# A change to a kernel

A Trainium2 kernel in raw Bass. Each change is traced through the code before it is run; then its result is given, and at the end why.

## The inputs

From the reference program:

~~~python
D_MODEL = 1024
BATCH = 1
SEQ = 512
DEPTH = 1
D_MIX = D_MODEL
EPS = 1e-6
ROPE_THETA = 10000.0
MLA_HEADS = 8
MLA_QK_NOPE = 64
MLA_QK_ROPE = 32
MLA_QK_DIM = MLA_QK_NOPE + MLA_QK_ROPE
MLA_V_DIM = 64
MLA_Q_RANK = 256
MLA_KV_RANK = 128
MLA_WIDTH = MLA_HEADS * MLA_V_DIM
ATTN_BLOCK = 128
RET_HEADS = 8
RET_HEAD_DIM = 64
RET_WIDTH = RET_HEADS * RET_HEAD_DIM
RET_CHUNK = 128
IN_SPLITS = (
    MLA_Q_RANK,
    MLA_KV_RANK,
    MLA_QK_ROPE,
    RET_WIDTH, RET_WIDTH, RET_WIDTH, RET_WIDTH,
)
IN_COLS = sum(IN_SPLITS)
PEER_HEADS = 8
PEER_N_KEYS = 128
PEER_N_EXPERTS = PEER_N_KEYS * PEER_N_KEYS
PEER_KEY_DIM = 256
PEER_HALF = PEER_KEY_DIM // 2
PEER_TOPK = 16
PEER_TOKEN_BLOCK = 128
DEPTH_2 = 2
N_MIXERS = 4
NORM_EPS = 1e-6
HEAD_DIM = 64
NEG_INF = -1e30
POOL_WINDOWS = (2, 4, 8, 16)
POOL_GROUP = D_MODEL // len(POOL_WINDOWS)
DIFF_HEADS = D_MODEL // (2 * HEAD_DIM)
DIFF_SUBLN_EPS = 1e-5
Q_BLOCK = 128
LRU_WIDTH = D_MODEL
LRU_BLOCKS = D_MODEL // HEAD_DIM
def setup_inputs(seed=0):
    out = dict(first_inputs(seed))
    for name, value in second_inputs(seed + 1).items():
        if name != "x":
            out[name + "_2"] = value
    return out
def setup_inputs(seed=0):
    import zlib
    import numpy as np
    out = dict(_drawn_inputs(seed))
    spreads = {}
    factors = {'g_q_norm': 8.0,
     'g_kv_norm': 3.652,
     'g_ret_norm': 11.146,
     'diff_lam_q1_2': 3.364,
     'ffn_conv_b_2': 4.471,
     'g_norm2': 4.142,
     'diff_lam_k2_2': 2.808}
    for name, (base, spread) in spreads.items():
        noise = np.random.default_rng([zlib.crc32(name.encode()), seed]).standard_normal(out[name].shape)
        drawn = base * np.exp(spread * noise) if base else spread * noise
        out[name] = jnp.asarray(drawn.astype(out[name].dtype))
    for name, factor in factors.items():
        out[name] = (out[name] * factor).astype(out[name].dtype)
    return out
~~~

## The kernel

This version passes the check below. Parts that the changes do not touch are left out, as marked.

~~~python
from contextlib import ExitStack
import numpy as np
import concourse.bass as bass
from concourse import mybir
F32 = mybir.dt.float32
F32R = mybir.dt.float32r
I32 = mybir.dt.int32
U32 = mybir.dt.uint32
ACT = mybir.ActivationFunctionType
ALU = mybir.AluOpType
AX = mybir.AxisListType.X
P = 128
D, T = 1024, 512
KT, TT = D // P, T // P
EPS = 1e-6
ROPE_THETA = 10000.0
MLA_H, NOPE, ROPE, MLA_V, Q_RANK = 8, 64, 32, 64, 256
MLA_QK = NOPE + ROPE
RET_H, RET_D = 8, 64
PEER_H, PEER_KEYS, TOPK = 8, 128, 16
N_EXP = PEER_KEYS * PEER_KEYS
DIFF_H, HD = 8, 64
SUBLN_EPS = 1e-5
LAM_INIT = float(0.8 - 0.6 * np.exp(-0.3))
D_FF = 2816
FT = D_FF // P
# ... lines 27 to 30 left out
CHUNK, STAGES, SLOTS = 2048, 2, 4
C_LAT, C_KV, C_RQK, C_RG, C_RV = 0, 1, 2, 6, 8
C_UQ, C_UKV, C_OUT, C_QUERY, C_PEER = 10, 11, 12, 16, 24
# ... lines 34 to 36 left out
C_QKV = C_FFN1 + 2 * FT
C_WO = C_QKV + 12
# ... lines 39 to 47 left out
ONES, IDENT, SWAP64, SWAP96, BLOCKMEAN, CAUSAL, IOTA = range(7)
NTAB = 7
TB = 32
SP = 128
TD = T - SP
SLOT_GROUPS = P // SP
ROUNDS = PEER_H * TOPK // SLOT_GROUPS
# ... lines 55 to 70 left out
def build(nc, A, O):
    out = O.get("out")
    with ExitStack() as ctx:
# ... lines 74 to 79 left out
        xT = sb("xT", [P, KT, T])
        hH = sb("hH", [P, KT, T], F32R)
        hL = sb("hL", [P, KT, T], F32R)
        stage = [sb(f"stage{i}", [P, CHUNK]) for i in range(STAGES)]
        wH = [sb(f"wH{i}", [P, CHUNK], F32R) for i in range(SLOTS)]
        wL = [sb(f"wL{i}", [P, CHUNK], F32R) for i in range(SLOTS)]
        vec = sb("vec", [P, NVEC])
        tab = sb("tab", [P, NTAB, P])
        mod = sb("mod", [P, 48])
        gain1 = sb("gain1", [P, KT])
        gain2 = sb("gain2", [P, KT])
        small = sb("small", [P, 16])
        scr = sb("scr", [P, 9, T])
# ... lines 93 to 98 left out
        sc = small[:, 8:8 + KT]
        ps = ctx.enter_context(nc.psum_tensor("ps", [P, 8, T], F32))
        def col(name, i=0, n=1):
            o, m = VEC[name]
            assert i + n <= m
            return vec[:, o + i:o + i + n]
        with ExitStack() as s1:
            ada = [sb(f"ada{i}", [P, CHUNK], scope=s1) for i in range(4)]
            ada_sum1 = sb("ada_sum1", [P, CHUNK], scope=s1)
# ... lines 108 to 162 left out
        both = tab[:, IDENT, :] if SLOT_GROUPS == 1 else sinkv[:, 0:SP]
        PAD = 8
# ... lines 165 to 182 left out
        ld_const = sem("ld_const")
        ld_x = sem("ld_x")
        ld_ada = [sem(f"ld_ada{i}") for i in range(4)]
# ... lines 186 to 189 left out
        s_ada = sems("ada", "silu", "exp", "summed", "cols", "mod")
        s_norm = sems("norm", "diag", "spread", "sq", "sum", "rec", "root", "xr", "t", "hi", "lo")
        NORMS = (("norm1", KT, 1), ("normq", 2, 1), ("normkv", 1, 1), ("norm2", KT, 1), ("final1", KT, 0),
# ... lines 193 to 199 stand in the diff
            for t in range(TT):
                m = pe.matmul(ps[:, bank + t, 0:weights.shape[1]], sq[:, t * P:(t + 1) * P], weights, start=first,
                              stop=last)
            return m
        FOLDED = ("ffn0", "mix1", "ffn1")
        def norm_out(k):
            return scr[:, (7, 8, 0, 1)[k % 4], :]
        def norm_bank(name):
            return 3 if name in ("mix1", "ffn1") else 0 if name in ("final1", "final2") else 7
        def n_at(name, what):
            at = 0
            for n, tiles, split in NORMS:
                if n == name:
                    return at
                if n == "mix0" and what in ("sq", "sum"):
                    continue
                if what in ("rec", "root"):
                    at += 1
# ... lines 218 to 224 stand in the diff
        s_turn = sems("turn", "proj", "copied", "perm", "roped")
        s_rp = sems("rproj", "proj", "gate", "value")
        s_rt = sems("ret", "scores", "decayed", "y", "ycopied", "ld0", "ld1", "ld2", "ld3")
        s_rn = sems("retn", "mean", "cent", "sq", "var", "rec", "root", "scaled", "spread", "gexp", "gated", "yn", "hi", "lo")
        s_mr = sems("mrope", "proj", "copied", "perm", "roped", "kr")
        s_mk = sems("mkv", "k", "kcopied", "v", "vcopied")
        s_ma = sems("mla", "scores", "negmax", "exp", "probs", "trans", "pt", "o", "hi", "lo")
        s_wo = sems("wout", "proj", "added")
        s_q = sems("query", "keys", "proj", "copied", "scores", "scopied", "top", "negbest", "gexp", "chosen",
# ... lines 234 to 241 left out
        s_f = sems("ffn", "proj", "conv", "gelu", "act", "hi", "lo", "o", "added")
# ... lines 243 to 249 left out
        def load(sp, c, src, c0=None):
            k = c if c0 is None else c0
            n = src.shape[-1]
            if k >= STAGES:
                sp.wait_ge(w_split, c - (STAGES - 1))
            sp.dma_start(stage[k % STAGES][:, 0:n], src).then_inc(ld_stage[k % STAGES], 16)
# ... lines 256 to 280 left out
        def split_hi_at(act, k):
            if k < C_END:
                split_hi(act, k, chunk_len(k))
        def split_lo_at(dve, k):
            if k < C_END:
                split_lo(dve, k, chunk_len(k))
        def three(pe, dst, lh, ll, rh, rl, first, last, begins=False):
            m = pe.matmul(dst, lh, rl, start=first, stop=False)
            if begins:
                m.then_inc(w_begun, 1)
            pe.matmul(dst, ll, rh, start=False, stop=False)
            return pe.matmul(dst, lh, rh, start=False, stop=last)
        def product(pe, k, dst, cols, nkt, width, rH, rL, done, begins, arriving=None):
            wh = wH[k % SLOTS][:, 0:nkt * width].rearrange("p (k n) -> p k n", k=nkt)
            wl = wL[k % SLOTS][:, 0:nkt * width].rearrange("p (k n) -> p k n", k=nkt)
# ... lines 296 to 317 left out
            return decay[0][0:RET_H, m * P:(m + 1) * P]
        block = ctx.enter_context(nc.Block())
# ... lines 320 to 337 stand in the diff
            load(sp, C_UKV, A["w_ukv_l"])
            for r in range(16):
# ... lines 340 to 348 stand in the diff
            sp.dma_start(posi[:, :], A["positions_l"][:, T:2 * T].broadcast_to([P, T])).then_inc(ld_const, 16)
            load(sp, C_QUERY, A["w_query_l"][0])
            load(sp, C_QUERY + 1, A["w_query_l"][1])
            sp.wait_ge(s_wo["added"], KT)
            sp.dma_start(keysT[:, :, :], A["keys_l"]).then_inc(s_q["keys"], 16)
# ... lines 354 to 411 left out
            for k in range(4):
                load(sp, C_WO + k, A["w_o_l"][k])
            ffn_loads(1, C_FFN2)
            for k in range(KT):
                sp.wait_ge(s_norm["t"], n_at("final2", "t") + k + 1)
                sp.dma_start(out[:, k, :], xT[:, k, :]).then_inc(stored, 16)
# ... lines 418 to 432 stand in the diff
                if late:
                    act.wait_ge(*late)
                    for k in range(nkt):
                        act.activation(dstH[:, k, :], src(k), ACT.Identity,
                                       scale=col(NORM_GAIN[name], k)).then_inc(s["hi"], 1)
                if squared:
                    squared()
                act.wait_ge(s["rec"], n_at(name, "rec") + 1)
                of, to = (colr[:, 1, :], colr[:, 2, :]) if name in COLUMN else (scr[:, 4, :], scr[:, 3, :])
                act.activation(to, of, ACT.Sqrt).then_inc(s["root"], 1)
                for c in beside:
                    split_hi_at(act, c)
                if mod_at:
                    act.wait_ge(s_ada["mod"], mod_at)
                if name in FOLDED:
                    return
                if name in NORM_GAIN:
                    for k in range(nkt if dstH is not None else 0):
                        act.wait_ge(s["t"], n_at(name, "t") + k + 1)
                        act.activation(dstH[:, k, :], norm_out(k), ACT.Copy).then_inc(s["hi"], 1)
# ... lines 453 to 474 stand in the diff
                act.dma_start(decay4[h % 4], A["decays"][h]).then_inc(s_rt[f"ld{h % 4}"], 16)
            act.wait_ge(s_norm["lo"], n_at("norm1", "lo") + KT)
# ... lines 477 to 550 left out
            for u in range(MLA_H * TT):
# ... lines 552 to 555 left out
                act.activation(scr[:, u % 2, 0:n], ps[:, u % 2, 0:n], ACT.Exp, bias=stats[:, 1, u:u + 1],
                               scale=MLA_QK ** -0.5, accum_out=stats[:, 2, u:u + 1]).then_inc(s_ma["exp"], 1)
                if u >= 2:
                    mla_pt(u - 2)
# ... lines 560 to 570 stand in the diff
                    act.wait_ge(s_q["top"], t - 1)
                act.activation(sc_k[t % 2][:, :, :], ps[:, 2 + t % 2, :].rearrange("p (a n) -> p a n", n=P),
                               ACT.Copy).then_inc(s_q["scopied"], 1)
            for t in range(16):
                if t % 2 == 0:
                    split_hi_at(act, C_QUERY + t // 2 + 2)
                act.wait_ge(s_q["proj"], t + 1)
                if t >= 2:
                    act.wait_ge(s_q["scores"], t - 1)
# ... lines 580 to 701 left out
            norm("ffn0", lambda k: xT[:, k, :], KT, dstH=hH, dstL=hL,
                 ready=(s_p["added"], 0), pairs=True)
# ... lines 704 to 706 left out
            norm("mix1", lambda k: xT[:, k, :], KT, dstH=hH, dstL=hL,
                 ready=(s_f["added"], KT * (FT - 1)))
# ... lines 709 to 731 left out
            for u in range(DIFF_H * TT):
# ... lines 733 to 735 left out
                for c in range(2):
                    act.activation(scr[:, 2 * (u % 2) + c, :], ps[:, 2 * (u % 2) + c, :], ACT.Exp,
                                   bias=dstat[:, 1, u, c:c + 1], scale=HD ** -0.5,
# ... lines 739 to 744 left out
            act.wait_ge(s_dn["sum"], 1)
            act.activation(scr[0:DIFF_H, 5, :], ps[0:DIFF_H, 1, :], ACT.Square,
                           scale=SUBLN_EPS ** 0.5).then_inc(s_dn["eps"], 1)
            act.wait_ge(s_dn["rec"], 1)
            act.activation(scr[0:DIFF_H, 1, :], scr[0:DIFF_H, 0, :], ACT.Sqrt).then_inc(s_dn["root"], 1)
# ... lines 750 to 759 stand in the diff
        @block.vector
        def _(dve):
            chain = Chain(dve, v_chain)
            def rsqrt(var, root, rec_done, root_done, n):
# ... lines 764 to 772 left out
            def diagonal(root, diag):
                dve.tensor_tensor(diag.rearrange("p (t n) -> p t n", t=TT),
                                  tab[:, IDENT, :].unsqueeze(1).broadcast_to([P, TT, P]),
                                  root.unsqueeze(2).broadcast_to([P, TT, P]), ALU.mult).then_inc(s_norm["diag"], 1)
            def column_root(name, nkt):
                s = s_norm
                dve.wait_ge(s["sum"], n_at(name, "sum") + nkt)
                chain(dve.tensor_scalar(colr[:, 0, :], ps[:, column_banks(name)[0]:column_banks(name)[0] + TT, 0],
                                        1.0 / (nkt * P), EPS,
                                        ALU.mult, ALU.add))
                dve.reciprocal(colr[:, 1, :], colr[:, 0, :]).then_inc(s["rec"], 1)
# ... lines 784 to 789 stand in the diff
                    return column_root(name, nkt)
                dve.wait_ge(s["sum"], n_at(name, "sum") + nkt)
# ... lines 792 to 798 stand in the diff
                        dve.wait_ge(s["hi"], n_at(name, "hi") + k + 1)
                        dve.scalar_tensor_tensor(dstL[:, k, :], src(k), col(NORM_GAIN[name], k), dstH[:, k, :],
# ... lines 801 to 808 stand in the diff
                if name in NORM_GAIN:
                    for k in range(nkt):
                        if dst is None and k >= 4:
                            dve.wait_ge(s["lo"], n_at(name, "lo") + k - 3)
                        dve.scalar_tensor_tensor(norm_out(k) if dst is None else dst(k), src(k),
# ... lines 814 to 831 stand in the diff
                mid = float(np.float32(two_pi - hi))
                mid = float((np.float32(mid).view(np.uint32) & np.uint32(0xFFFFF000)).view(np.float32))
                lo = float(np.float32(two_pi - hi - mid))
# ... lines 835 to 851 left out
            def rope(x, swapped, tabs, n, done):
                tmp = scr[0:n, 0, :]
# ... lines 854 to 885 stand in the diff
            split_lo_at(dve, 2)
            split_lo_at(dve, 3)
            for t in range(8):
                if t % 2 == 0:
                    split_lo_at(dve, C_RQK + t // 2 + 2)
                dve.wait_ge(s_turn["perm"], t + 1)
                rope(qk[:, t, :], ps[:, 2 + t % 2, :], lambda q: rope_r[:, q, :], P, s_turn["roped"])
                dve.wait_ge(s_turn["roped"], t + 1)
# ... lines 894 to 900 left out
            chain(dve.tensor_copy(sinkv[:, 22:24], tab[:, BLOCKMEAN, 0:P:RET_D]))
            for j in range(8):
                c, tt = j // TT, j % TT
                dve.wait_ge(s_rp["proj"], 4 + j + 1)
                dve.tensor_copy(rv[:, tt, c * 256:(c + 1) * 256], ps[:, 4 + j % 2, 0:256]).then_inc(s_rp["value"], 1)
# ... lines 906 to 914 stand in the diff
                    w = stage[r % 2][:, j * D:(j + 1) * D]
                    if k == 0:
                        op = dve.tensor_scalar(total[:, :], w, sc[:, 0:1], None, ALU.mult)
                    else:
# ... lines 919 to 925 stand in the diff
                if w >= 2:
                    dve.wait_ge(s_rt["y"], 2 * (w - 1))
                for half in range(2):
                    h = 2 * m + half
                    dve.wait_ge(s_rt["scores"], 2 * w + half + 1)
                    dve.wait_ge(s_rt[f"ld{h % 4}"], 16 * (h // 4 + 1))
                    dve.tensor_tensor(scr[:, 1 + 2 * (w % 2) + half, 0:n], ps[:, ret_bank(w, half), 0:n],
                                      decay4[h % 4][:, 0:n], ALU.mult).then_inc(s_rt["decayed"], 1)
                ada_chunk(w)
                if w in (4, 8):
                    b = w // 4 - 1
# ... lines 937 to 945 stand in the diff
                dve.wait_ge(s_rn["mean"], 2 * b + 2)
                dve.tensor_tensor(y, y, ps[:, 6 * b:6 * b + 2, :], ALU.subtract).then_inc(s_rn["cent"], 1)
            chain(dve.tensor_copy(decay[0][0:RET_H, :].rearrange("p (h n) -> p h n", n=RET_D),
                                  tab[0:RET_H, IDENT, 0:RET_H].unsqueeze(2).broadcast_to([RET_H, RET_H, RET_D])))
            for m in range(4):
                dve.wait_ge(s_rn["sq"], m // 2 + 1)
                op = dve.scalar_tensor_tensor(qk[:, m, :], qk[:, m, :], col("g_ret", m), rg[:, m, :], ALU.mult, ALU.mult)
            chain(op)
            var, recip, root, scale = (scr[0:RET_H, q, :] for q in (1, 2, 3, 4))
# ... lines 955 to 990 left out
                dve.tensor_tensor(hL[:, m, :], ps[:, 4 + m % 2, :], hH[:, m, :], ALU.subtract).then_inc(s_ma["lo"], 1)
# ... lines 992 to 1004 left out
            for k in range(4):
                split_lo_at(dve, C_OUT + k + 2)
                for j in range(2):
                    t = 2 * k + j
# ... lines 1009 to 1016 stand in the diff
                        lambda vals, masked, v, i: dve.max_index(i[:, 0:8], v[:, 0:8], vals),
                        lambda vals, masked, v, i: dve.match_replace(masked, v[:, 0:8], vals, FAR_BELOW),
# ... lines 1019 to 1048 left out
            def row_places():
                for g in range(SLOT_GROUPS):
                    at, own = slice(g * SP, (g + 1) * SP), slice(g * ROUNDS, (g + 1) * ROUNDS)
# ... lines 1052 to 1277 left out
                dve.tensor_tensor(xT[:, d, :], xT[:, d, :], ps[:, 4 + d % 4, :], ALU.add).then_inc(s["added"], 1)
# ... lines 1279 to 1343 left out
            root = scr[:, 6, :].unsqueeze(1).broadcast_to([P, 2, T])
# ... lines 1345 to 1361 left out
            for q in range(2):
                op = dve.tensor_tensor_reduce(out=sinkv[:, 0:HD], in0=lams[:, 2 * q, :], in1=lams[:, 2 * q + 1, :],
                                              scale=1.0, scalar=0.0, op0=ALU.mult, op1=ALU.add,
# ... lines 1365 to 1392 left out
            var, recip, root, scale = (scr[0:DIFF_H, q, :] for q in (2, 0, 1, 4))
# ... lines 1394 to 1402 left out
            for h in range(DIFF_H):
                dve.wait_ge(s_dn["spread"], h + 1)
                dve.scalar_tensor_tensor(dqk[:, h, :], dqk[:, h, :], col("subln"), ps[:, h % 4, :], ALU.mult,
                                         ALU.mult).then_inc(s_dn["yn"], 1)
            for k in range(4):
                split_lo_at(dve, C_WO + k + 2)
                for j in range(2):
# ... lines 1410 to 1415 stand in the diff
            dve.wait_ge(s_f["added"], f_at(1, "added") + KT * FT)
            norm("final2", lambda k: xT[:, k, :], KT, dst=lambda k: xT[:, k, :])
        @block.gpsimd
        def _(pool):
            def norm_low(name, nkt, dstH, dstL, src=None):
                for k in range(nkt):
                    pool.wait_ge(s_norm["hi"], n_at(name, "hi") + k + 1)
                    pool.tensor_tensor(dstL[:, k, :], norm_out(k) if src is None else src(k), dstH[:, k, :],
                                       ALU.subtract).then_inc(s_norm["lo"], 1)
            for m in range(4):
                pool.wait_ge(s_rn["hi"], m + 1)
                pool.tensor_tensor(hL[:, 4 + m, :], qk[:, m, :], hH[:, 4 + m, :], ALU.subtract).then_inc(s_rn["lo"], 1)
# ... lines 1428 to 1436 left out
            for h in range(DIFF_H):
                pool.wait_ge(s_dn["hi"], h + 1)
                pool.tensor_tensor(hL[:, h, :], dqk[:, h, :], hH[:, h, :], ALU.subtract).then_inc(s_dn["lo"], 1)
        @block.tensor
# ... lines 1441 to 1446 stand in the diff
                        token_sums(pe, column_banks(name)[0], scr[:, k % 2, :], tab[:, ONES, 0:1], k == 0, k == nkt - 1
                                   ).then_inc(s["sum"], 1)
                        continue
                    pe.matmul(ps[:, norm_bank(name), :], tab[:, ONES, :], scr[:, k % 2, :], start=k == 0,
                              stop=k == nkt - 1).then_inc(s["sum"], 1)
            def spread_root(name, diag, bank, n):
                pe.wait_ge(s_norm["diag"], n)
                pe.matmul(ps[:, bank, :], tab[:, ONES, :], diag, start=True, stop=True).then_inc(s_norm["spread"], 1)
            def chunk(k, i=0, per=0):
# ... lines 1456 to 1461 stand in the diff
                for f in range(n):
# ... lines 1463 to 1481 stand in the diff
                            s_turn["proj"], t == 2)
            for t in range(9):
                if t < 8:
                    if t % 2 == 0:
                        chunk(C_RQK + t // 2)
                    if t >= 2:
                        pe.wait_ge(s_turn["copied"], 4 + t - 1)
                    else:
                        pe.wait_ge(s_turn["copied"], t + 3)
                    tile(C_RQK + t // 2, t % 2, ps[:, t % 2, :], s_turn["proj"])
# ... lines 1492 to 1503 left out
                tile(C_RG + t // 2, t % 2, ps[:, t % 2, :], s_rp["proj"])
            norm("normkv", 1)
            for j in range(8):
# ... lines 1507 to 1511 left out
                wh = wH[c % SLOTS][:, :].rearrange("p (k n) -> p k n", k=KT)
                wl = wL[c % SLOTS][:, :].rearrange("p (k n) -> p k n", k=KT)
# ... lines 1514 to 1521 left out
            def ret_y(w):
# ... lines 1523 to 1526 left out
                for half in range(2):
                    h, rows = 2 * m + half, slice(half * RET_D, (half + 1) * RET_D)
                    pe.matmul(ps[rows, 4 + m % 2, J * P:T], rv[:, J, h * RET_D:(h + 1) * RET_D],
# ... lines 1530 to 1536 stand in the diff
                if w >= 2:
                    pe.wait_ge(s_rt["decayed"], 2 * (w - 1))
                for half in range(2):
                    rows = slice(half * RET_D, (half + 1) * RET_D)
                    pe.matmul(ps[:, ret_bank(w, half), 0:T - J * P], qk[rows, 4 + m, J * P:(J + 1) * P],
# ... lines 1542 to 1588 left out
            for tt in range(TT):
# ... lines 1590 to 1592 left out
                dst = ps[:, 4 + tt % 2, :].rearrange("p (h n) -> p h n", n=MLA_V)
# ... lines 1594 to 1609 left out
            def mla_out(h):
                pe.wait_ge(s_ma["pt"], TT * (h + 1))
                mm, half = h // 2, (h % 2) * MLA_V
# ... lines 1613 to 1637 left out
                tile(C_OUT + t // 2, t % 2, ps[:, t % 4, :], s_wo["proj"])
# ... lines 1639 to 1641 left out
            def key_scores(t):
                pe.wait_ge(s_q["copied"], t + 1)
                if t >= 2:
                    pe.wait_ge(s_q["scopied"], t - 1)
# ... lines 1646 to 1648 left out
                m.then_inc(s_q["scores"], 1)
            for t in range(16):
                if t % 2 == 0:
# ... lines 1652 to 1658 stand in the diff
            for k in range(KT):
                for g in range(SLOT_GROUPS):
                    dst = ps[g * SP:(g + 1) * SP, 6 + k // 4, k % 4 * P:(k % 4 + 1) * P]
                    pe.matmul(dst, hH[:, k, 0:SP].bitcast(F32), tab[:, IDENT, :], start=True, stop=False)
                    m = pe.matmul(dst, hL[:, k, 0:SP].bitcast(F32), tab[:, IDENT, :], start=False, stop=True)
# ... lines 1664 to 1713 left out
            def peer_pe(s0, i=0, first=False, last=False):
# ... lines 1715 to 1717 left out
                wh = wH[k % SLOTS][:, :].rearrange("p (m d) -> p m d", m=2)
                wl = wL[k % SLOTS][:, :].rearrange("p (m d) -> p m d", m=2)
# ... lines 1720 to 1749 left out
            for t in range(KT):
                g, e = t // 2, slice((t % 2) * P, (t % 2 + 1) * P)
                pe.wait_ge(s_p["win"], g + 1)
                if t >= 4:
                    pe.wait_ge(s_p["added"], t - 3)
                for k in range(2):
                    m = pe.matmul(ps[:, t % 4, :], wp[:, g, k, e], window(g)[:, k, :], start=k == 0, stop=k == 1)
                m.then_inc(s_p["proj"], 1)
            def ffn_pe(l, c, s0, i=0, has_a=True, has_o=True, up=None, down=None):
                s = s_f
                if has_a:
                    k = c + (max(0, 2 * s0 - 1) if up is None else up)
# ... lines 1762 to 1772 stand in the diff
                    pe.wait_ge(s["lo"], f_at(l, "lo") + s0 + 2 * i)
                    par = (s0 - 1) % 2
                    for d in range(KT):
                        if s0 > 1 or d >= 4:
                            pe.wait_ge(s["added"], f_at(l, "added") + KT * (s0 - 1) + d - 3 + 2 * KT * i)
                        cols = slice(d * P, (d + 1) * P)
# ... lines 1779 to 1801 left out
                    tile(C_QKV + t // 2, t % 2, ps[:, t % 2, :], s_turn["proj"], halves_of("mix1") if t == 0 else None)
# ... lines 1803 to 1810 left out
            for j in range(16):
# ... lines 1812 to 1816 left out
                wh = wH[c % SLOTS][:, :].rearrange("p (k n) -> p k n", k=KT)
                wl = wL[c % SLOTS][:, :].rearrange("p (k n) -> p k n", k=KT)
# ... lines 1819 to 1850 left out
            for u in range(DIFF_H * TT):
                h, qt = u // TT, u % TT
                for c in range(2):
                    if u >= 2:
                        pe.wait_ge(s_da["exp"], 2 * (u - 2) + c + 1)
                    half = slice(c * HD, (c + 1) * HD)
# ... lines 1857 to 1875 left out
            for t in range(KT):
                if t % 2 == 0:
                    chunk(C_WO + t // 2)
                if t >= 4:
                    pe.wait_ge(s_wo["added"], KT + t - 3)
                tile(C_WO + t // 2, t % 2, ps[:, 4 + t % 4, :], s_wo["proj"],
                     (lambda q: (s_dn["lo"], q + 1)) if t == 0 else None)
            norm("ffn1", KT)
            ffn_tensor(1, C_FFN2)
# ... lines 1885 to 1891 stand in the diff
    inv64 = np.float32(ROPE_THETA) ** (-np.arange(0, 64, 2, dtype=np.float32) / np.float32(64))
    inv32 = np.float32(ROPE_THETA) ** (-np.arange(0, 32, 2, dtype=np.float32) / np.float32(32))
    p = np.arange(P)
# ... lines 1895 to 1898 left out
    tables = np.zeros((P, NTAB, P), np.float32)
# ... lines 1900 to 1919 left out
def layout(inputs):
    g = {k: np.asarray(v) for k, v in inputs.items()}
    def cols(v):
# ... lines 1923 to 1990 left out
~~~

## The check

Each version is built for the chip and then run in the instruction-level simulator with its race detector on. The run must end, and the outputs must be finite and agree with the reference within bounds. A version can fail by a data race, a semaphore race, a deadlock, NaN or inf, wrong values, a read of memory that it has not written, or a refusal by the build. The simulator fills memory that was never written with NaN and refuses most reads of bytes that still belong to an earlier tile.

## Change 1, to the kernel above

~~~diff
--- before.py
+++ after.py
@@ -193,7 +193,12 @@
                  ("mix0", KT, 0), ("ffn0", KT, 1), ("mix1", KT, 1), ("ffn1", KT, 1), ("final2", KT, 0))
         NORM_GAIN = {"normq": "g_q", "normkv": "g_kv", "final1": "g_final", "mix0": "mix0", "ffn0": "ffn0",
                      "mix1": "mix1", "ffn1": "ffn1", "final2": "final"}
-        COLUMN = ("norm1", "norm2", "final2")
+        COLUMN = ('norm1', 'norm2', 'final2')
+        RUNNING = ('norm2', 'ffn1')
+        def square(k):
+            return scr[:, (5, 0, 1, 2, 3, 4, 7, 8)[k], :]
+        ADA1 = 2 * KT - 2
+        ADA_LANDED = (2, 3)
         def column_banks(name):
             return (0, 1) if name == "final2" else (4, 6)
         def token_sums(pe, bank, sq, weights, first, last):
@@ -218,7 +223,7 @@
                 elif what == "xr":
                     at += 0 if n in NORM_GAIN else tiles
                 elif what == "t":
-                    at += 0 if n in FOLDED else tiles
+                    at += tiles if n in NORM_GAIN and n not in FOLDED else 0
                 else:
                     at += tiles * split if what in ("hi", "lo") else tiles
         s_tab = sems("ropetab", "arg", "sin")
@@ -320,18 +325,23 @@
         @block.sync
         def _(sp):
             sp.dma_start(vec[:, :], A["vectors"]).then_inc(ld_const, 16)
+            sp.dma_start(tab[:, :, :], A["tables"]).then_inc(ld_const, 16)
+            sp.dma_start(xT[:, :, :], A["x_l"]).then_inc(ld_x, 16)
+            for k in range(KT - 1):
+                if k >= 4:
+                    sp.wait_ge(s_ada["summed"], 2 * (k - 3))
+                sp.dma_start(ada[k % 4][:, :], A["w_ada_l"][k]).then_inc(ld_ada[k % 4], 16)
+            sp.wait_ge(s_ada["summed"], KT)
+            for j in range(2):
+                half = slice(j * D, (j + 1) * D)
+                if j == 1:
+                    sp.wait_ge(s_ada["summed"], KT + 1)
+                sp.dma_start(ada[3][:, half], A["w_ada_l"][KT - 1][:, half]).then_inc(ld_ada[3 - 2 * j], 16)
+            for k in range(2):
+                load(sp, k, [A["w_lat0"], A["w_lat1"]][k])
             sp.dma_start(posi[:, :], A["positions_l"][:, 0:T].broadcast_to([P, T])).then_inc(ld_const, 16)
             sp.dma_start(lams[:, :, :].rearrange("p a b -> p (a b)"),
                          A["lams"].broadcast_to([P, 4 * HD])).then_inc(ld_const, 16)
-            sp.dma_start(tab[:, :, :], A["tables"]).then_inc(ld_const, 16)
-            for k in range(KT):
-                if k == 4:
-                    sp.dma_start(xT[:, :, :], A["x_l"]).then_inc(ld_x, 16)
-                if k >= 4:
-                    sp.wait_ge(s_ada["summed"], k - 3)
-                sp.dma_start(ada[k % 4][:, :], A["w_ada_l"][k]).then_inc(ld_ada[k % 4], 16)
-            for k in range(2):
-                load(sp, k, [A["w_lat0"], A["w_lat1"]][k])
             for k in range(8):
                 load(sp, 2 + k, A["w_ret_l"][k])
             load(sp, C_UQ, A["w_uq_l"])
@@ -340,9 +350,9 @@
                 if r < 2:
                     sp.wait_ge(w_split, C_UQ + r + 1)
                 else:
-                    sp.wait_ge(s_ada["summed"], KT + 2 * (r - 1))
+                    sp.wait_ge(s_ada["summed"], ADA1 + 2 * (r - 1))
                 sp.dma_start(stage[r % 2][:, :], A["w_ada_l"][KT + r]).then_inc(ld_ada[r % 2], 16)
-            sp.wait_ge(s_ada["summed"], KT + 32)
+            sp.wait_ge(s_ada["summed"], ADA1 + 32)
             for k in range(4):
                 load(sp, C_OUT + k, A["w_out_l"][k])
             sp.wait_ge(s_tab["arg"], 3)
@@ -418,15 +428,16 @@
             sp.wait_ge(stored, 16 * KT)
         @block.scalar
         def _(act):
-            def norm(name, src, nkt, gains=None, shifts=None, dstH=None, dstL=None, ready=None, mod_at=None,
-                     late=None, pairs=False, squared=None, beside=()):
+            def norm(name, src, nkt, shifts=None, dstH=None, dstL=None, ready=None, mod_at=None,
+                     late=None, pairs=False, squares=True, squared=None, beside=()):
                 s = s_norm
-                for k in range(nkt):
+                for k in range(nkt if squares else 0):
                     if ready:
                         act.wait_ge(ready[0], ready[1] + (k // 2 * 2 + 2 if pairs else k + 1))
-                    if k >= 2:
+                    if k >= 2 and name not in RUNNING:
                         act.wait_ge(s["sum"], n_at(name, "sum") + k - 1)
-                    act.activation(scr[:, k % 2, :], src(k), ACT.Square).then_inc(s["sq"], 1)
+                    act.activation(square(k) if name in RUNNING else scr[:, k % 2, :], src(k),
+                                   ACT.Square).then_inc(s["sq"], 1)
                     if name in FOLDED and not late:
                         act.activation(dstH[:, k, :], src(k), ACT.Identity,
                                        scale=col(NORM_GAIN[name], k)).then_inc(s["hi"], 1)
@@ -453,22 +464,17 @@
                     return
                 for k in range(nkt):
                     act.wait_ge(s["xr"], n_at(name, "xr") + k + 1)
-                    if k >= 2:
-                        act.wait_ge(s["lo"], n_at(name, "lo") + k - 1)
-                    d = scr[:, 7 + k % 2, :]
-                    act.activation(d, scr[:, k % 2, :], ACT.Identity, scale=gains(k),
-                                   bias=shifts(k)).then_inc(s["t"], 1)
-                    act.wait_ge(s["t"], n_at(name, "t") + k + 1)
-                    act.activation(dstH[:, k, :], d, ACT.Copy).then_inc(s["hi"], 1)
+                    act.activation(dstH[:, k, :], square(k), ACT.Identity, bias=shifts(k)).then_inc(s["hi"], 1)
             def rope_tables(n, tabs):
                 for q in range(2):
                     act.wait_ge(s_tab["arg"], 2 * n + q + 1)
                     act.activation(tabs(q), tabs(q), ACT.Sin).then_inc(s_tab["sin"], 1)
-            act.wait_ge(ld_const, 64)
+            act.wait_ge(ld_const, 32)
             act.activation(sc1[:, :], col("c", 0, 8), ACT.Exp, scale=-1.0).then_inc(s_ada["exp"], 1)
             act.wait_ge(ld_x, 16)
-            norm("norm1", lambda k: xT[:, k, :], KT, lambda k: gain1[:, k:k + 1], lambda k: mod[:, k:k + 1],
-                 dstH=hH, dstL=hL, mod_at=2, beside=(0, 1))
+            norm("norm1", lambda k: xT[:, k, :], KT, lambda k: mod[:, k:k + 1],
+                 dstH=hH, dstL=hL, mod_at=3, beside=(0,))
+            split_hi_at(act, 1)
             def load_decay(h):
                 if h >= 4:
                     act.wait_ge(s_rt["decayed"], 2 * TT * (h // 2 - 1))
@@ -560,11 +566,18 @@
             mla_pt(MLA_H * TT - 2)
             mla_pt(MLA_H * TT - 1)
             mla_hi(MLA_H // 2 - 1)
-            for k in range(4):
-                split_hi_at(act, C_OUT + k + 2)
-            norm("norm2", lambda k: xT[:, k, :], KT, lambda k: gain2[:, k:k + 1], lambda k: mod[:, 24 + k:25 + k],
+            def out_squares(name, c, at):
+                split_hi_at(act, c + 2)
+                split_hi_at(act, c + 3)
+                for k in range(KT):
+                    act.wait_ge(s_wo["added"], at + k + 1)
+                    act.activation(square(k), xT[:, k, :], ACT.Square).then_inc(s_norm["sq"], 1)
+                    if k in (0, 2):
+                        split_hi_at(act, c + 4 + k // 2)
+            out_squares("norm2", C_OUT, 0)
+            norm("norm2", lambda k: xT[:, k, :], KT, lambda k: mod[:, 24 + k:25 + k],
                  dstH=hH, dstL=hL,
-                 ready=(s_wo["added"], 0), mod_at=4)
+                 squares=False, mod_at=5)
             def keys_copy(t):
                 act.wait_ge(s_q["scores"], t + 1)
                 if t >= 2:
@@ -750,10 +763,9 @@
             for h in range(DIFF_H):
                 act.wait_ge(s_dn["yn"], h + 1)
                 act.activation(hH[:, h, :], dqk[:, h, :], ACT.Copy).then_inc(s_dn["hi"], 1)
-            for k in range(4):
-                split_hi_at(act, C_WO + k + 2)
+            out_squares("ffn1", C_WO, KT)
             norm("ffn1", lambda k: xT[:, k, :], KT, dstH=hH, dstL=hL,
-                 ready=(s_wo["added"], KT), late=(s_wo["added"], 2 * KT))
+                 squares=False, late=(s_wo["added"], 2 * KT))
             ffn_scalar(1, C_FFN2)
             norm("final2", lambda k: xT[:, k, :], KT,
                  ready=(s_f["added"], f_at(1, "added") + KT * (FT - 1)))
@@ -784,6 +796,11 @@
                 dve.wait_ge(s["root"], n_at(name, "root") + 1)
                 refine(colr[:, 0, :], colr[:, 2, :], colr[:, 3, :], colr[:, 4, :])
                 diagonal(colr[:, 4, :], scr[:, 6, :])
+            def running_sum(name, k):
+                dve.wait_ge(s_norm["sq"], n_at(name, "sq") + k + 1)
+                if k >= 2:
+                    dve.wait_ge(s_norm["sum"], n_at(name, "sum") + k - 1)
+                dve.tensor_tensor(square(0), square(0), square(k), ALU.add).then_inc(s_norm["sum"], 1)
             def norm_root(name, nkt):
                 s = s_norm
                 if name in COLUMN:
@@ -792,7 +809,7 @@
                 chain(dve.tensor_scalar(scr[:, 2, :], ps[:, norm_bank(name), :], 1.0 / (nkt * P), EPS, ALU.mult,
                                         ALU.add))
                 rsqrt(scr[:, 2, :], scr[:, 6, :], s["rec"], s["root"], n_at(name, "root") + 1)
-            def norm(name, src, nkt, dst=None, dstL=None, dstH=None, rooted=False):
+            def norm(name, src, nkt, dst=None, dstL=None, dstH=None, gains=None, shifts=None):
                 s = s_norm
                 if name in FOLDED:
                     for k in range(nkt):
@@ -801,8 +818,7 @@
                                                  ALU.mult, ALU.subtract).then_inc(s["lo"], 1)
                     norm_root(name, nkt)
                     return
-                if not rooted:
-                    norm_root(name, nkt)
+                norm_root(name, nkt)
                 root = ps[:, column_banks(name)[1], :] if name in COLUMN else scr[:, 6, :]
                 if name in COLUMN:
                     dve.wait_ge(s["spread"], {"norm1": 1, "norm2": 2, "final2": 5}[name])
@@ -814,18 +830,24 @@
                                                  col(NORM_GAIN[name], k), root, ALU.mult,
                                                  ALU.mult).then_inc(s["t"], 1)
                     return
+                scale_rows(name, src, range(nkt), gains, dstL, dstH, shifts)
+            def scale_row(name, src, k, gains):
+                root = ps[:, column_banks(name)[1], :]
+                dve.scalar_tensor_tensor(square(k), src(k), gains(k), root, ALU.mult, ALU.mult).then_inc(s_norm["xr"], 1)
+            def scale_rows(name, src, ks, gains, dstL, dstH, shifts, done=0):
                 def low(k):
-                    dve.wait_ge(s["hi"], n_at(name, "hi") + k + 1)
-                    dve.tensor_tensor(dstL[:, k, :], scr[:, 7 + k % 2, :], dstH[:, k, :],
-                                      ALU.subtract).then_inc(s["lo"], 1)
-                for k in range(nkt):
-                    if k >= 2:
-                        dve.wait_ge(s["t"], n_at(name, "t") + k - 1)
-                    dve.tensor_tensor(scr[:, k % 2, :], src(k), root, ALU.mult).then_inc(s["xr"], 1)
-                    if dst is None and k >= 1:
+                    dve.wait_ge(s_norm["hi"], n_at(name, "hi") + k + 1)
+                    dve.scalar_tensor_tensor(dstL[:, k, :], square(k), shifts(k), dstH[:, k, :], ALU.add,
+                                             ALU.subtract).then_inc(s_norm["lo"], 1)
+                for k in ks:
+                    if k + done < len(ks):
+                        scale_row(name, src, k + done, gains)
+                    if k + done >= 1 and done == 0:
                         low(k - 1)
-                if dst is None:
-                    low(nkt - 1)
+                    if done:
+                        low(k)
+                if not done:
+                    low(ks[-1])
             def rope_args(n, tabs, positions, inv, temps=(5, 6), parts=(0, 1)):
                 two_pi = 2.0 * np.pi
                 hi = float(np.float32(6.28125))
@@ -854,32 +876,56 @@
                 chain(dve.tensor_tensor(tmp, swapped, tabs(1)[0:n], ALU.mult))
                 chain(dve.tensor_tensor(x, x, tabs(0)[0:n], ALU.mult))
                 dve.tensor_tensor(x, x, tmp, ALU.add).then_inc(done, 1)
-            dve.wait_ge(ld_const, 64)
+            dve.wait_ge(ld_const, 32)
             dve.wait_ge(s_ada["exp"], 1)
             chain(dve.tensor_scalar(sc1[:, :], sc1[:, :], 1.0, None, ALU.add))
             chain(dve.reciprocal(sc1[:, :], sc1[:, :]))
             dve.tensor_tensor(sc[:, :], sc1[:, :], col("c", 0, 8), ALU.mult).then_inc(s_ada["silu"], 1)
             dve.wait_ge(s_ada["silu"], 1)
-            for k in range(KT):
-                dve.wait_ge(ld_ada[k % 4], 16 * (k // 4 + 1))
-                if k == 0:
-                    op = dve.tensor_scalar(ada_sum1[:, :], ada[0][:, :], sc[:, 0:1], None, ALU.mult)
-                else:
-                    op = dve.scalar_tensor_tensor(ada_sum1[:, :], ada[k % 4][:, :], sc[:, k:k + 1], ada_sum1[:, :],
-                                                  ALU.mult, ALU.add)
-                op.then_inc(s_ada["summed"], 1)
-                dve.wait_ge(s_ada["summed"], k + 1)
-            norm_root("norm1", KT)
-            split_lo_at(dve, 0)
-            dve.wait_ge(s_ada["cols"], 1)
-            dve.tensor_tensor(mod[:, 0:16], ps[:, 0, 0:16], col("b_ada", 0, 16), ALU.add).then_inc(s_ada["mod"], 1)
-            dve.wait_ge(s_ada["mod"], 1)
             def gain(g, scale, name):
                 chain(dve.tensor_scalar(g[:, :], scale, 1.0, None, ALU.add))
                 dve.tensor_tensor(g[:, :], g[:, :], col(name, 0, 8), ALU.mult).then_inc(s_ada["mod"], 1)
-            gain(gain1, mod[:, 8:16], "g_norm1")
-            norm("norm1", lambda k: xT[:, k, :], KT, dstL=hL, dstH=hH, rooted=True)
+            def ada_part(k, total, n, first):
+                w = ada[k // 2 % 4][:, k % 2 * D:(k % 2 + 1) * D]
+                if first:
+                    op = dve.tensor_scalar(total, w, sc[:, k % KT:k % KT + 1], None, ALU.mult)
+                else:
+                    op = dve.scalar_tensor_tensor(total, w, sc[:, k % KT:k % KT + 1], total, ALU.mult, ALU.add)
+                op.then_inc(s_ada["summed"], 1)
+                dve.wait_ge(s_ada["summed"], n)
+            for k in range(KT):
+                if k % 2 == 0:
+                    dve.wait_ge(ld_ada[k // 2], 16)
+                ada_part(k, ada_sum1[:, D:2 * D], k + 1, k == 0)
+            for k in range(2, KT):
+                if k < KT - 1 and k % 2 == 0:
+                    dve.wait_ge(ld_ada[k // 2], 32)
+                if k == KT - 1:
+                    dve.wait_ge(ld_ada[1], 48)
+                ada_part(KT + k, ada_sum1[:, 0:D], KT + k - 1, k == 2)
+                if k == 2:
+                    norm_root("norm1", KT)
+                if k == 3:
+                    dve.wait_ge(s_ada["cols"], 1)
+                    dve.tensor_tensor(mod[:, 8:16], ps[:, 0, 8:16], col("b_ada", 8, 8), ALU.add).then_inc(s_ada["mod"], 1)
+                    dve.wait_ge(s_ada["mod"], 1)
+                    gain(gain1, mod[:, 8:16], "g_norm1")
+                if k == 5:
+                    dve.wait_ge(s_ada["cols"], 2)
+                    chain(dve.tensor_tensor(mod[:, 0:8], ps[:, 0, 16:24], col("b_ada", 0, 8), ALU.add))
+                    chain(dve.tensor_tensor(mod[:, 0:8], mod[:, 0:8], ps[:, 0, 24:32], ALU.add))
+            norm1 = ("norm1", lambda k: xT[:, k, :])
+            dve.wait_ge(s_ada["mod"], 2)
+            dve.wait_ge(s_norm["spread"], 1)
+            for k in range(2):
+                scale_row(*norm1, k, lambda k: gain1[:, k:k + 1])
+            dve.wait_ge(s_ada["cols"], 3)
+            dve.tensor_tensor(mod[:, 0:8], ps[:, 0, 0:8], mod[:, 0:8], ALU.add).then_inc(s_ada["mod"], 1)
+            split_lo_at(dve, 0)
+            dve.wait_ge(s_ada["mod"], 3)
+            scale_rows(*norm1, range(KT), lambda k: gain1[:, k:k + 1], hL, hH, lambda k: mod[:, k:k + 1], done=2)
             split_lo_at(dve, 1)
+            dve.wait_ge(ld_const, 64)
             dve.wait_ge(s_norm["lo"], n_at("norm1", "lo") + KT)
             rope_args(0, lambda q: rope_r[:, q, :], posi[:, :], col("inv64"))
             rope_sign(0, lambda q: rope_r[:, q, :], col("sign64"))
@@ -906,9 +952,9 @@
             split_lo_at(dve, C_RV + 2)
             split_lo_at(dve, C_RV + 3)
             def ada_chunk(r):
-                dve.wait_ge(ld_ada[r % 2], 16 * (KT // 4 + r // 2 + 1))
+                dve.wait_ge(ld_ada[r % 2], 16 * (ADA_LANDED[r % 2] + r // 2 + 1))
                 if r % 4 == 0 and r >= 8:
-                    dve.wait_ge(s_ada["cols"], r // 4)
+                    dve.wait_ge(s_ada["cols"], r // 4 + 2)
                 total = ada_sum[r // 4 % 2]
                 for j in range(2):
                     k = 2 * (r % 4) + j
@@ -919,7 +965,7 @@
                         op = dve.scalar_tensor_tensor(total[:, :], w, sc[:, k:k + 1], total[:, :], ALU.mult,
                                                       ALU.add)
                     op.then_inc(s_ada["summed"], 1)
-                    dve.wait_ge(s_ada["summed"], KT + 2 * r + j + 1)
+                    dve.wait_ge(s_ada["summed"], ADA1 + 2 * r + j + 1)
             for w in range(RET_H // 2 * TT):
                 m, J = w // TT, w % TT
                 n = T - P * J
@@ -937,9 +983,9 @@
                     dve.wait_ge(s_rn["gexp"], b + 1)
                     dve.tensor_tensor(rg[:, 2 * b:2 * b + 2, :], rg[:, 2 * b:2 * b + 2, :], gate,
                                       ALU.mult).then_inc(s_rn["gated"], 1)
-            dve.wait_ge(s_ada["cols"], 5)
+            dve.wait_ge(s_ada["cols"], 7)
             dve.tensor_tensor(mod[:, 16:48], ps[:, 3, 16:48], col("b_ada", 16, 32), ALU.add).then_inc(s_ada["mod"], 1)
-            dve.wait_ge(s_ada["mod"], 3)
+            dve.wait_ge(s_ada["mod"], 4)
             gain(gain2, mod[:, 32:40], "g_norm2")
             for b in range(2):
                 y = qk[:, 2 * b:2 * b + 2, :]
@@ -1009,8 +1055,12 @@
                     dve.wait_ge(s_wo["proj"], t + 1)
                     dve.scalar_tensor_tensor(xT[:, t, :], ps[:, t % 4, :], mod[:, 16 + t:17 + t], xT[:, t, :],
                                              ALU.mult, ALU.add).then_inc(s_wo["added"], 1)
+                    if t >= 2:
+                        running_sum("norm2", t - 1)
+            running_sum("norm2", KT - 1)
             dve.wait_ge(s_wo["added"], KT)
-            norm("norm2", lambda k: xT[:, k, :], KT, dstL=hL, dstH=hH)
+            norm("norm2", lambda k: xT[:, k, :], KT, dstL=hL, dstH=hH, gains=lambda k: gain2[:, k:k + 1],
+                 shifts=lambda k: mod[:, 24 + k:25 + k])
             def top16(rows):
                 for q, step in enumerate((
                         lambda vals, masked, v, i: dve.max(v[:, 0:8], vals),
@@ -1410,6 +1460,9 @@
                     t = 2 * k + j
                     dve.wait_ge(s_wo["proj"], KT + t + 1)
                     dve.tensor_tensor(xT[:, t, :], xT[:, t, :], ps[:, 4 + t % 4, :], ALU.add).then_inc(s_wo["added"], 1)
+                    if t >= 2:
+                        running_sum("ffn1", t - 1)
+            running_sum("ffn1", KT - 1)
             dve.wait_ge(s_wo["added"], KT + KT)
             norm("ffn1", lambda k: xT[:, k, :], KT, dstL=hL, dstH=hH)
             ffn_vector(1, C_FFN2)
@@ -1441,6 +1494,14 @@
         def _(pe):
             def norm(name, nkt):
                 s = s_norm
+                if name in RUNNING:
+                    pe.wait_ge(s["sum"], n_at(name, "sum") + nkt - 1)
+                    if name in COLUMN:
+                        m = token_sums(pe, column_banks(name)[0], square(0), tab[:, ONES, 0:1], True, True)
+                    else:
+                        m = pe.matmul(ps[:, norm_bank(name), :], tab[:, ONES, :], square(0), start=True, stop=True)
+                    m.then_inc(s["sum"], 1)
+                    return
                 for k in range(nkt):
                     pe.wait_ge(s["sq"], n_at(name, "sq") + k + 1)
                     if name in COLUMN:
@@ -1456,6 +1517,17 @@
                 pe.wait_ge(w_split, k + 1 + i * per)
             def tile(k, j, dst, done, arriving=None):
                 product(pe, k, dst, slice(j * P, (j + 1) * P), KT, 256, hH, hL, done, j == 0, arriving)
+            def pair(k, dsts, done, arriving):
+                wh = wH[k % SLOTS][:, :].rearrange("p (k n) -> p k n", k=KT)
+                wl = wL[k % SLOTS][:, :].rearrange("p (k n) -> p k n", k=KT)
+                for q in range(KT):
+                    pe.wait_ge(*arriving(q))
+                    for j in range(2):
+                        cols = slice(j * P, (j + 1) * P)
+                        m = three(pe, dsts[j], wh[:, q, cols], wl[:, q, cols], hH[:, q, :], hL[:, q, :], q == 0,
+                                  q == KT - 1, j == 0 and q == 0)
+                        if q == KT - 1:
+                            m.then_inc(done, 1)
             def halves_of(name):
                 return lambda q: (s_norm["lo"], n_at(name, "lo") + q + 1)
             def mod_cols(bank, first, weights, n):
@@ -1463,19 +1535,28 @@
                     m = pe.matmul(ps[:, bank, first + f:first + f + 1], weights[:, f * P:(f + 1) * P],
                                   tab[:, ONES, 0:1], start=True, stop=True)
                 m.then_inc(s_ada["cols"], 1)
-            pe.wait_ge(ld_const, 64)
+            pe.wait_ge(ld_const, 32)
             norm("norm1", KT)
             pe.wait_ge(s_ada["summed"], KT)
-            mod_cols(0, 0, ada_sum1, 16)
+            mod_cols(0, 8, ada_sum1[:, D:2 * D], KT)
+            pe.wait_ge(ld_ada[0], 32)
+            for k in range(2):
+                for f in range(KT):
+                    m = pe.matmul(ps[:, 0, 16 + 8 * k + f:17 + 8 * k + f], ada[0][:, k * D + f * P:k * D + (f + 1) * P],
+                                  sc[:, k:k + 1], start=True, stop=True)
+            m.then_inc(s_ada["cols"], 1)
             spread_root("norm1", scr[:, 6, :], 6, 1)
-            pe.wait_ge(s_ada["mod"], 1)
+            pe.wait_ge(s_ada["summed"], ADA1)
+            mod_cols(0, 0, ada_sum1[:, 0:D], KT)
+            pe.wait_ge(s_ada["mod"], 3)
             for t in range(4):
                 if t % 2 == 0:
                     chunk(C_LAT + t // 2)
                 if t >= 2:
                     pe.wait_ge(s_turn["copied"], t - 1)
                 if t < 2:
-                    tile(C_LAT, t, ps[:, t % 2, :], s_turn["proj"], halves_of("norm1") if t == 0 else None)
+                    if t == 0:
+                        pair(C_LAT, (ps[:, 0, :], ps[:, 1, :]), s_turn["proj"], halves_of("norm1"))
                 else:
                     n = P if t == 2 else MLA_QK
                     product(pe, C_KV, ps[0:n, t % 2, :], slice((t - 2) * P, (t - 2) * P + n), KT, 224, hH, hL,
@@ -1530,7 +1611,7 @@
                               scr[:, 1 + 2 * (w % 2) + half, 0:T - J * P], start=J == 0,
                               stop=J == TT - 1).then_inc(s_rt["y"], 1)
             def late_mod(g):
-                pe.wait_ge(s_ada["summed"], KT + 8 * (g + 1))
+                pe.wait_ge(s_ada["summed"], ADA1 + 8 * (g + 1))
                 mod_cols(3, 16 + 8 * g, ada_sum[g % 2], 8)
             for w in range(RET_H // 2 * TT):
                 m, J = w // TT, w % TT
@@ -1652,7 +1733,10 @@
                     chunk(C_QUERY + t // 2)
                 if t >= 2:
                     pe.wait_ge(s_q["copied"], t - 1)
-                tile(C_QUERY + t // 2, t % 2, ps[:, t % 2, :], s_q["proj"], halves_of("norm2") if t == 0 else None)
+                if t == 0:
+                    pair(C_QUERY, (ps[:, 0, :], ps[:, 1, :]), s_q["proj"], halves_of("norm2"))
+                elif t >= 2:
+                    tile(C_QUERY + t // 2, t % 2, ps[:, t % 2, :], s_q["proj"])
                 if t >= 1:
                     key_scores(t - 1)
             key_scores(15)
@@ -1762,11 +1846,12 @@
                     chunk(k, i, 4)
                     if s0 >= 2:
                         pe.wait_ge(s["act"], f_at(l, "act") + s0 - 1 + 2 * i)
-                    for m in range(2):
+                    if c == k:
+                        pair(k, (ps[:, 0, :], ps[:, 1, :]), s["proj"], halves_of(f"ffn{l}"))
+                    for m in range(2 if c != k else 0):
                         if isinstance(i, int) and s0 == 1 and m == 1:
                             pe.wait_ge(s_norm["rec"], n_at(f"ffn{l}", "rec") + 1)
-                        tile(k, m, ps[:, 2 * (s0 % 2) + m, :], s["proj"],
-                             halves_of(f"ffn{l}") if c == k and m == 0 else None)
+                        tile(k, m, ps[:, 2 * (s0 % 2) + m, :], s["proj"])
                 if has_o:
                     k = c + (2 * s0 if down is None else down)
                     chunk(k, i, 4)
@@ -1885,7 +1970,7 @@
             norm("final2", KT)
             spread_root("final2", scr[:, 6, :], 1, 5)
 def ada_chunks(w):
-    a = w[:, 0:2 * D].reshape(KT, P, 2 * D)
+    a = w[:, 0:2 * D].reshape(KT // 2, 2, P, 2, D)[:, :, :, ::-1].transpose(3, 0, 2, 1, 4).reshape(KT, P, 2 * D)
     b = w[:, 2 * D:].reshape(KT // 2, 2, P, 4, D).transpose(3, 0, 2, 1, 4).reshape(2 * KT, P, 2 * D)
     return np.concatenate([a, b], axis=0)
 def constants():
~~~

### Trace

**Step 1. The hunks in order.**
- Names: `RUNNING`, `square(k)` (scr rows 5,0,1,2,3,4,7,8), `ADA1 = 14`, `ADA_LANDED`; `n_at` for "t".
- Sync: `vec`, `tab`, `xT` first, then the ada chunks, the last in halves, then `posi`/`lams`; later counts use `ADA1`.
- Scalar: `norm` writes `hi` from `square(k)`; `ld_const` 32; `out_squares`; `mod_at` 3 and 5.
- Vector: `running_sum`, `scale_row(s)`, two-part ada sum, `mod` built in three pieces from PSUM bank 0, cols counts +2.
- Tensor: `RUNNING` norms take one matmul; `pair` for C_LAT, C_QUERY and the first ffn chunk; bank 0 gets three rounds of columns.
- Host: `ada_chunks` reorders the first 2D columns.

**Step 2. Do the ada chunks match their readers?** The reshape gives (4,2,P,2,D) with halves reversed. Chunks 0–3 hold columns D:2D and chunks 4–7 hold columns 0:D, two K tiles per chunk. `ada_part(0..7)` reads `ada[k//2]` into `ada_sum1[:, D:2*D]`, summed 1..8. `ada_part(8+k)`, k=2: `ada[5%4=1]` half 0, summed 9; k=7: `ada[3]` half 1, summed 14 = `ADA1`. K tiles 0 and 1 (chunk 4, `ada[0]`) go to the tensor engine with `sc[:, k:k+1]`. The sum is complete.

**Step 3. DMA counts.** `ld_ada[0]` takes 16 and 32; `[1]` takes 16, 32 and 48; `[2]` and `[3]` take 16 and 32. The third increment of `[1]` is issued after summed 9, and the vector wait for 32 stands before that part. `ADA_LANDED = (2, 3)` agrees. Chunk 4 waits for summed 2, chunk 6 for 6, the halves for 8 and 9, so no buffer is overwritten unread.

**Step 4. Can `ld_const` 32 pass on the wrong DMAs?** The Trainium skill's DMA page warns that DMAs in flight on one semaphore can fill each other's count. `posi` is issued after summed 9, which follows the vector queue's own wait for 32, so `vec` and `tab` have landed before `posi` can add anything. The tensor engine's late wait for 32 is therefore met only with both present. `posi` is read after `dve.wait_ge(ld_const, 64)`.

**Step 5. mod and cols counts.** mod: 1 (scale), 2 (`gain1`), 3 (shift), 4, 5 (`gain2`). Scalar `mod_at` 3 and 5 agree. cols: 1, 2, 3, then 4..7 for `late_mod`; at r=8 the wait is 4 and the final wait is 7. The vector engine reads `gain2` without waiting for mod 5, but later `chain`ed vector instructions complete in between on a strict FIFO queue.

**Step 6. norm1 rows.** Squares use scr 0 and 1; `scale_row` starts after spread 1, which follows all the sums. Eight separate rows are then used. Row 6 (the diagonal) is not in `square`. `done=2`: at k=0 row 2 is scaled, then `low(0)` waits hi 1; at k=5 row 7; k=6 and 7 only `low`. `xr` reaches 8, `hi` 8, `lo` 8. "t" is not incremented by norm1 and norm2, and the new `n_at` adds 0 for them.

**Step 7. Does `out_squares` deadlock?** Vector t=2 needs sq 2. Scalar k=0 needs added 1, then `split_hi(c+4)`, whose stage load needs w_split `C_OUT+3`; that is given by vector's `split_lo(C_OUT+2)` before t=0. Scalar k=1 needs added 2. Vector t=3 needs sq 3, and scalar k=2 needs added 3. `split_hi(c+5)` precedes vector's `split_lo(c+5)` at k=3. It drains as far as the printed lines show; the body of `split_hi` is left out. `running_sum` makes 7 increments (k=1..7), and the tensor engine waits `nkt - 1` and adds the eighth.

**Step 8. `pair`.** Two groups go in separate banks 0 and 1, `w_begun` once, `done` twice, lo waited per q. At C_QUERY t=1 issues nothing new and `key_scores(0)` still runs. The ffn case `c == k` is the first chunk, whose old banks were also 0 and 1.

**Step 9. Bank 0 in the norm1 phase.** Tensor order:
`mod_cols(0, 8, ada_sum1[:, D:2 * D], KT)` → cols 1; `pe.wait_ge(ld_ada[0], 32)`; sixteen matmuls into `ps[:, 0, 16+8*k+f]` → cols 2; then `spread_root`, then a wait for summed 14.
Vector order at k == 3: `dve.wait_ge(s_ada["cols"], 1)`, then a read of `ps[:, 0, 8:16]`.
Question: does anything keep the sixteen writes from overlapping that read? The write side waits only for `ld_ada[0]` 32, a DMA released at summed 2. It does not wait for mod 1. The read side waits for cols 1, not 2. The `norm_root` at k == 2 uses `sum` increments made before `mod_cols`, and its `root` comes from the scalar engine, so it carries nothing about the sixteen. Diag is needed only by `spread_root`, after them. The two are unordered.

Columns 8..15 and 16..31 differ in bytes but lie in the same 2 KiB bank on all four quadrants. The skill's PSUM page states that a TensorE write and a VectorE read of one bank and quadrant at once collide, even in disjoint columns, and that the guard must go by bank. The suspicion stands.

**Step 10. The other bank 0 accesses.** The k == 5 reads of 16:32 wait cols 2 and are chained before summed 14, which gates `mod_cols(0, 0, ...)`. The last read waits cols 3, and `pair` waits mod 3. These close. In the removed code the bank was written once (16 columns) and read after cols 1, and `pe.wait_ge(s_ada["mod"], 1)` preceded its next use, so this overlap is new.

**Step 11. Overlap in time.** After summed 8 the tensor engine does 8 + 16 small fp32 matmuls. The vector engine does one 1024-wide part, the root round trip, another part, then the read. Either may arrive first; chunk 4's landing also shifts it.

**Step 12. Weighing.** Counts, rows, chunk layout and queue order close. The one open place is the k == 3 read of bank 0 against the sixteen matmuls. The forecast is a PSUM bank conflict there. What remains uncertain is whether the detector judges PSUM by bank or by bytes; by bytes the version would pass.

Verdict before the run: it fails with a data race (chance of passing: 42 in 100).

### Result

The version failed with a data race.

~~~text
PsumBankConflict: PSUM bank conflict (core 0): DVE READ(ps) and the earlier PE WRITE(ps) both use PSUM bank 0, partitions 0-31, and nothing orders them: the earlier instruction is PE instruction #56 and engine DVE is only synchronized with PE instructions through #40.
Prior Instruction I-8327 :  PE Matmult out=[dt.float32@ps_set+31:[[4096, 128], [1, 1]]] in=[dt.float32@sb_small_set+9:[[16, 128], [1, 1]], dt.float32@sb_ada0_set+1920:[[2048, 128], [1, 128]]] start_tensor_calc=True stop_tensor_calc=True tile_size=(128, 128) tile_position=(0, 0)  update:S[ada_cols]++1
Current Instruction I-2518 : DVE TensorTensor wait:S[ada_cols]>=1 out=[dt.float32@sb_mod_set+8:[[48, 128], [1, 8]]] in=[dt.float32@ps_set+8:[[4096, 128], [1, 8]], dt.float32@sb_vec_set+16:[[316, 128], [1, 8]]] op=AluOpType.add  update:S[ada_mod]++1
~~~

## Trying a fix

Step 9's fault: PE #56 is the last of sixteen matmuls (column 31, `ps_set+31`); cols 1 covers only #40 (32 `token_sums` plus 8), before the DVE read at `ps_set+8`. The read must follow all sixteen, so it waits for cols 2, leaving the tensor queue unheld.

~~~diff
--- before.py
+++ after.py
@@ -907,5 +907,5 @@
                     norm_root("norm1", KT)
                 if k == 3:
-                    dve.wait_ge(s_ada["cols"], 1)
+                    dve.wait_ge(s_ada["cols"], 2)
                     dve.tensor_tensor(mod[:, 8:16], ps[:, 0, 8:16], col("b_ada", 8, 8), ALU.add).then_inc(s_ada["mod"], 1)
                     dve.wait_ge(s_ada["mod"], 1)
~~~

The second cols increment sits on PE #56, so the read of columns 8 to 15 follows every earlier bank 0 write, and the next writes wait for summed 14, after both reads. No cycle forms: the sixteen matmuls need chunk 4, released at summed 2, and `sc`. All counts stay unchanged. The remaining risk is a second fault hidden behind this one, perhaps in `out_squares` or in rows whose readers stand in left-out lines. Chance of passing: 82 in 100.

The patched version passed the check.

The run confirms that vector's wait for cols 2 orders the k == 3 read after the sixteen matmuls; the patched version was not run on a chip. The patch cures the fault. It gives up an overlap: the scale read, `gain1` and vector's parts for k = 4 and 5 now wait for chunk 4 and those matmuls, as the parts for k = 6 and 7 did before through the wait at k == 5. The wait for cols 2 at k == 5 is now redundant. The printed lines show no other place to mend.

## Why change 1 failed

The deciding rule is one bank and quadrant, not one byte. It stands in the Trainium skill's PSUM page and in the message ("both use PSUM bank 0, partitions 0-31").

In the original, one sixteen-column round was read after cols 1, and tensor then waited for mod 1.

On a chip (not run) overlap in time would raise `PSUM_COLLISION` and could spoil the scale values, by the same page.

The trace in hindsight. Right cause: step 9 decided it, with the exact pair of the message, and it holds.

One detail of step 1 is false: `RUNNING` norms do not all take one matmul, since `norm2` goes through `token_sums`, which issues four. The result settles the doubt in step 12 for this pair: the detector judges a PE write and a DVE read of PSUM by bank and quadrant, since columns 8 to 15 and 16 to 31 share no byte. That the patched version passes agrees with the closings in steps 2 to 8 and 10 as far as the simulator sees. Steps 5 and 10 lean on `chain`, and step 7 on `split_hi`, whose bodies are not printed. The trace named no second fault, and the run showed none.

To carry over. When one round of matmuls into a PSUM bank becomes several rounds with their own semaphore counts, check each read of an early round against the later rounds' writes to the same bank and quadrant, even where the columns differ.
